# A change to a kernel

A Trainium2 kernel in raw Bass. Each change is traced through the code before it is run; then its result is given, and at the end why.

## The inputs

From the reference program:

~~~python
D_MODEL = 1024
BATCH = 1
SEQ = 256
DEPTH = 2
DEC_BATCH = 8
DEC_SEQ = 8
PAST_LEN = 2048
PAGE_SIZE = 128
POOL_GROUPS = 4
POOL_GROUP_DIM = 128
POOL_WIDTH = POOL_GROUPS * POOL_GROUP_DIM
POOL_WINDOWS = (2, 4, 8, 16)
POOL_BUF = max(POOL_WINDOWS) - 1
POOL_OUT_GROUP = D_MODEL // POOL_GROUPS
CONV_WIDTH = 512
CONV_KERNEL = 31
CONV_BUF = CONV_KERNEL - 1
DN_HEADS = 4
DN_DK = 128
DN_DV = 128
DN_QK = DN_HEADS * DN_DK
DN_V = DN_HEADS * DN_DV
QKV_WIDTH = 2 * DN_QK + DN_V
SHORT_KERNEL = 4
SHORT_BUF = SHORT_KERNEL - 1
CHUNK = 64
N_BRANCH = 3
POOL_OFF = 0
CONV_A_OFF = POOL_OFF + POOL_WIDTH
CONV_B_OFF = CONV_A_OFF + CONV_WIDTH
QKV_OFF = CONV_B_OFF + CONV_WIDTH
Z_OFF = QKV_OFF + QKV_WIDTH
DNA_OFF = Z_OFF + DN_V
DNB_OFF = DNA_OFF + DN_HEADS
GATE_OFF = DNB_OFF + DN_HEADS
IN_COLS = GATE_OFF + N_BRANCH * D_MODEL
D_FF = 2816
N_EXPERTS = 8
TOP_K = 2
D_FF_EXPERT = 1408
N_DENSE = (DEPTH + 1) // 2
N_MOE = DEPTH // 2
DEEPNORM_ALPHA = (2 * DEPTH) ** 0.25
~~~

The reference program's inputs, by name, type and shape:

~~~text
x_prompt: float32 [1, 256, 1024]
x_sample: float32 [8, 8, 1024]
state_pool: float32 [2, 8, 15, 512]
state_conv: float32 [2, 8, 30, 512]
state_qkv_conv: float32 [2, 8, 3, 1536]
state_delta: float32 [2, 8, 4, 128, 128]
w_in: float32 [2, 1024, 6664]
w_pool: float32 [2, 4, 128, 256]
pool_scale: float32 [2, 1024]
w_dw: float32 [2, 31, 512]
b_dw: float32 [2, 512]
conv_ln_g: float32 [2, 512]
conv_ln_b: float32 [2, 512]
w_conv_out: float32 [2, 512, 1024]
w_short: float32 [2, 4, 1536]
a_log: float32 [2, 4]
dt_bias: float32 [2, 4]
dn_norm_g: float32 [2, 128]
w_dn_out: float32 [2, 512, 1024]
w_out: float32 [2, 1024, 1024]
ln1_g: float32 [2, 1024]
ln1_b: float32 [2, 1024]
ffn_wg: float32 [1, 1024, 2816]
ffn_wu: float32 [1, 1024, 2816]
ffn_wd: float32 [1, 2816, 1024]
w_router: float32 [1, 1024, 8]
b_router: float32 [1, 8]
moe_wg: float32 [1, 8, 1024, 1408]
moe_wu: float32 [1, 8, 1024, 1408]
moe_wd: float32 [1, 8, 1408, 1024]
ln2_g: float32 [2, 1024]
ln2_b: float32 [2, 1024]
~~~

## The kernel

This version passes the check below. Parts that the changes do not touch are left out, as marked.

~~~python
import numpy as np
DEPTH, D, SEQ, NSEQ, TS = 2, 1024, 256, 8, 8
T = SEQ + NSEQ * TS
KT = D // 128
H = 4
CK, SK_, PB = 31, 4, 15
CB, SB = CK - 1, SK_ - 1
FT = 11
NE = 8
CAP = 128
ALPHA = (2 * DEPTH) ** 0.25
CHUNK = 64
# ... lines 13 to 16 left out
FUNIT = FT * 128
# ... lines 18 to 22 left out
U_YP = U_G + N_G
# ... lines 24 to 28 left out
NOUT = 6 + 1 + H
FU = 2 * FT + 8
MG, MU, MD = 8, 8, FT
MN = MG + MU + MD
# ... lines 33 to 39 stand in the diff
               ("dn_g", 1), ("ln1_g", 8), ("ln1_b", 8), ("ln2_g", 8), ("ln2_b", 8), ("a_log", 4), ("dt", 4)):
    PAR[_n] = (_at, _w)
    _at += _w
NPAR = _at
CON = {}
_at = 0
# ... lines 46 to 52 stand in the diff
def build(nc, io):
    import concourse.bass as bass
    from concourse import mybir
    from contextlib import ExitStack
# ... lines 57 to 59 left out
    with ctx:
        base = (nc.sbuf_base + 31) // 32 * 32
        def size(shape):
            return (int(np.prod(shape[1:])) * 4 + 31) // 32 * 32
        def lay(at, *plan):
            out = []
            for name, shape, dt in plan:
                assert base + at + size(shape) <= nc.sbuf_usable_end, (name, base + at + size(shape))
                out.append(nc.alloc_sbuf_tensor_at(name, shape, dt, offset=base + at))
# ... lines 69 to 75 stand in the diff
            ("raw", [128, 3, 2, UNIT], f32),
            ("Wh", [128, 3, UNIT], f32r), ("Wl", [128, 3, UNIT], f32r),
            ("wab", [128, KT, 8], f32), ("wrt", [128, KT, NE], f32), ("brt", [128, NE], f32),
            ("sq", [128, 2, T], f32), ("std", [128, T], f32), ("rstd", [128, T], f32),
            ("ab", [128, 3, 8], f32),
            ("sc", [128, 9, 3, 4], f32),
# ... lines 82 to 88 stand in the diff
        (cxp, cxs, pxp, pxs, E1) = lay(EXT, ("cxp", [128, H, CB + SEQ], f32), ("cxs", [128, H, NSEQ, CB + TS], f32),
                                       ("pxp", [128, H, PB + SEQ], f32), ("pxs", [128, H, NSEQ, PB + TS], f32))
        (Ss, E2) = lay(EXT, ("Ss", [128, H, NSEQ, 128], f32))
        (qxp, qxs, qh, qT, kT, vT, Z, S, oT, tp, ts, TEMP) = lay(
# ... lines 93 to 103 left out
        (vblk, _) = lay(E3 - size([1, 2, T]) - 4 * size([1, H, 128]), ("vblk", [64, NSEQ, 128], f32))
        (pw, _) = lay(max(E1, E2), ("pw", [128, 2, PB + SEQ], f32))
# ... lines 106 to 111 left out
        (gexp, _) = lay(HT, ("gexp", [128, NE, 128], f32))
        (mraw, mh, ml, sg1, ACC) = lay(TOP, ("mraw", [128, MRAW, FUNIT], f32), ("mh", [128, MS, FUNIT], f32r),
                                       ("ml", [128, MS, FUNIT], f32r), ("sg1", [128, FUNIT], f32))
        assert ACC == HT + 2 * size([128, FT, T])
        (yh0, yl0, yh1, rk, rc, _) = lay(ACC + size([128, KT, T]), ("yh0", [128, D], f32r), ("yl0", [128, D], f32r),
                                         ("yh1", [128, D], f32r), ("rk", [128, 5, 3, NE], f32), ("rc", [128, 2, 3, NE, NE], f32))
        (yl1, _) = lay(SQAT, ("yl1", [128, D], f32r))
        assert size([1, D]) <= size([1, KT, NE]) + size([1, NE]) + size([1, 2, T]) + size([1, T])
        yh, yl = (yh0, yh1), (yl0, yl1)
        (sqx, _) = lay(sum(size(s) for s in ([1, NCON], [1, DEPTH, NPAR], [1, KT, T])), ("sqx", [128, KT, T], f32))
        XS = sum(size(s) for s in ([1, NCON], [1, DEPTH, NPAR], [1, KT, T]))
        (xeh, xel, xth, xtl, hTh, hTl, PT, Pm, E7) = lay(
            XS, ("xeh", [128, 2, KT, 2 * CAP], f32r), ("xel", [128, KT, 2 * CAP], f32r),
            ("xth", [128, 3, D], f32r), ("xtl", [128, 3, D], f32r),
# ... lines 126 to 131 stand in the diff
        def C(name, rows=128):
            o, w = CON[name]
            return con[0:rows, o:o + w]
        def ones(rows=128, n=128):
            return C("ones", rows).broadcast_to([rows, n])
        def picked(i):
            o, _ = CON["pick"]
# ... lines 139 to 141 left out
        def P(l, name, i=0):
            o, _ = PAR[name]
# ... lines 144 to 148 left out
        xa_in, xb_in, par_in, con_in, qh_in = sem("xa_in"), sem("xb_in"), sem("par_in"), sem("con_in"), sem("qh_in")
        state_in, ss_in, out_done = sem("state_in"), sem("ss_in"), sem("out_done")
        raw_in = [sem(f"raw_in{i}") for i in range(3)]
        w_hi, w_lo, unit_done = sem("w_hi"), sem("w_lo"), sem("unit_done")
        evict_act, evict_dve = sem("evict_act"), sem("evict_dve")
        hist_zero, vch, ach = sem("hist_zero"), sem("vch"), sem("ach")
        qc_done, qt_done, qs_done, sqr_done = sem("qc_done"), sem("qt_done"), sem("qs_done"), sem("sqr_done")
        ssq_done, nrm_root, nrm_inv = sem("ssq_done"), sem("nrm_root"), sem("nrm_inv")
        tails_done = sem("tails_done")
        ab_done, ab_copied, ab_act, ab_dve = sem("ab_done"), sem("ab_copied"), sem("ab_act"), sem("ab_dve")
        glu_done, conv_dve, tap_made, tap_added, z_done, d_made = sem("glu_done"), sem("conv_dve"), sem("tap_made"), sem("tap_added"), sem("z_done"), sem("d_made")
        ln_sum, ln_cent, ln_sq, ln_sqs = sem("ln_sum"), sem("ln_cent"), sem("ln_sq"), sem("ln_sqs")
        ln_std, ln_norm, aff_done, caff_done = sem("ln_std"), sem("ln_norm"), sem("aff_done"), sem("caff_done")
        yp_seen = sem("yp_seen")
        csig, csilu = sem("csig"), sem("csilu")
        split_hi, split_lo = sem("split_hi"), sem("split_lo")
        yp_done, mix_done = sem("yp_done"), sem("mix_done")
        dmm, d_act, d_dve = sem("dmm"), sem("d_act"), sem("d_dve")
        gb_made, dif_made, kdec_made, eg_made = sem("gb_made"), sem("dif_made"), sem("kdec_made"), sem("eg_made")
        arg_made, dec_made, xy0_made = sem("arg_made"), sem("dec_made"), sem("xy0_made")
        s_zero, rms_sq, rms_sum, rms_inv, o_made = sem("s_zero"), sem("rms_sq"), sem("rms_sum"), sem("rms_inv"), sem("o_made")
        vblk_made = sem("vblk_made")
        fraw_in = [sem(f"fraw_in{i}") for i in range(5)]
        f_hi, f_lo, f_done = sem("f_hi"), sem("f_lo"), sem("f_done")
        f_silu, f_uev, f_dev, f_h = sem("f_silu"), sem("f_uev"), sem("f_dev"), sem("f_h")
        f_hhi, f_hlo, acc_init = sem("f_hhi"), sem("f_hlo"), sem("acc_init")
        rt_done, rt_top, rt_exp, gx_made, gb_done, gb_copied = (
            sem("rt_done"), sem("rt_top"), sem("rt_exp"), sem("gx_made"), sem("gb_done"), sem("gb_copied"))
        xsum, asum, fsum, acc_summed = sem("xsum"), sem("asum"), sem("fsum"), sem("acc_summed")
        ab_made, ab_moved, rt_made, rt_moved = sem("ab_made"), sem("ab_moved"), sem("rt_made"), sem("rt_moved")
# ... lines 179 to 186 stand in the diff
        acc_ready = sem("acc_ready")
        block = ctx.enter_context(nc.Block())
        def rows(t):
            return 128 if t < 2 else 64
        def cols(t):
            return slice(128 * t, 128 * t + rows(t))
# ... lines 193 to 252 left out
        def tap_at(l, i, k):
            return (l * (4 - PTAP) + i - PTAP) * CK + k + 1
        def e_range(l):
# ... lines 256 to 266 stand in the diff
        def overflow(eng):
            eng.wait_ge(flag_made, 1)
            return eng.value_load(flag[0:1, 0:1], min_val=0, max_val=1) > 0
# ... lines 270 to 328 left out
        def _(sp):
# ... lines 330 to 336 left out
            def load_experts(l):
                lo, hi = e_range(l)
                with sp.Fori(lo, hi) as e:
                    for i in range(FU):
                        sp.wait_ge(f_lo, e * FU + (i + 1))
                        k = KT if i < 2 * FT else FT
                        if l == 0:
                            o = i * UNIT if i < 2 * FT else 2 * FT * UNIT + (i - 2 * FT) * FUNIT
                            src = io["w_ffn"][bass.ds(e, 1), :, o:o + k * 128].rearrange("e p n -> p (e n)")
                            dst = fraw[:, i % 5, 0:k * 128]
                        else:
# ... lines 348 to 353 left out
                            dst = fraw[:, i % 5, 0:k * 128].rearrange("p (k n) -> p k n", n=128)
                        sp.dma_start(dst, src).then_inc(fraw_in[i % 5], 16)
            sp.dma_start(X[:, 0:4, :], io["x"][:, 0:4, :]).then_inc(xa_in, 16)
            for l in range(DEPTH):
# ... lines 358 to 365 left out
                if l == 0:
                    for dst, src in ((con[:, :], io["con"]), (wrt[:, :, :], io["w_router"]), (brt[:, :], io["b_router"])):
                        sp.dma_start(dst, src).then_inc(con_in, 16)
                for dst, src in ((wab[:, :, :], io["w_ab"][l]), (cxs[:, :, :, :], io["st_conv"][l]),
                                 (pxs[:, :, :, :], io["st_pool"][l])):
                    sp.dma_start(dst, src).then_inc(state_in, 16)
                for b in range(2, NB):
                    load_block(l, b)
                    if b == (U_G + 20) // 2:
# ... lines 375 to 377 left out
                        for dst, src in ((io["o_conv_p"][l], cxp[:, :, SEQ:]), (io["o_conv_s"][l], cxs[:, :, :, :]),
                                         (io["o_pool_p"][l], pxp[:, :, SEQ:]), (io["o_pool_s"][l], pxs[:, :, :, :]),
                                         (io["o_qkv_p"][l], tp[:, :, :]), (io["o_qkv_s"][l], ts[:, :, :, :])):
                            sp.dma_start(dst, src).then_inc(out_done, 16)
# ... lines 382 to 396 left out
                else:
                    for n in range(MT):
                        if n >= MRAW:
                            sp.wait_ge(*m_rest(n - MRAW))
                        e, i = divmod(n, MN)
                        o = min(i, MG + MU) * FUNIT + max(i - MG - MU, 0) * D
                        sp.dma_start(mraw[:, n % MRAW, 0:mwidth(i)], io["w_moe"][e, :, o:o + mwidth(i)])\
                            .then_inc(m_raw[n % MRAW], 16)
                    with sp.If(overflow(sp)):
                        sp.wait_ge(m_acc, 4 * NE)
                        load_experts(l)
            for m in range(0, KT, 2):
                sp.wait_ge(aff_done, shifts(DEPTH, 1) - KT + m + 2)
                sp.dma_start(io["y"][:, m:m + 2, :], X[:, m:m + 2, :]).then_inc(out_done, 16)
            sp.wait_ge(out_done, (NOUT * DEPTH + KT // 2) * 16)
        @block.gpsimd
        def _(pool):
            def expert_rests(l):
                with pool.Fori(*e_range(l)) as e:
                    for i in range(FU):
                        w = UNIT if i < 2 * FT else FUNIT
                        pool.wait_ge(f_hi, e * FU + (i + 1))
                        pool.tensor_tensor(fl[:, i % 3, 0:w], fraw[:, i % 5, 0:w],
                                           fh[:, i % 3, 0:w].bitcast(f32), ALU.subtract).then_inc(f_lo, 1)
            def sums(ready, n0, done, d0):
                for m in range(1, KT):
# ... lines 423 to 425 left out
                    pool.tensor_tensor(rstd[:, :], acc[:, 0, :] if m == 1 else rstd[:, :], acc[:, m, :], ALU.add)\
                        .then_inc(done, 1)
                pool.wait_ge(done, d0 + KT - 1)
            def tap(l, i, k):
                if k == 0:
                    return
                n = tap_at(l, i, k)
# ... lines 433 to 438 stand in the diff
                    pool.wait_ge(split_lo, x_split(l))
                for z in (cxp[:, :, 0:CB], pxp[:, :, 0:PB], qxp[:, :, 0:SB], ab[:, :, :]):
                    pool.memset(z, 0.0).then_inc(hist_zero, 1)
                for kind, x in STEPS:
                    if kind == "ptap":
                        tap(l, *x)
                    elif kind == "unit" and x > U_WO:
                        m = x - U_WO
                        pool.wait_ge(*evicted(l, FIRST[x]))
                        if m > 1:
                            pool.wait_ge(xsum, l * (KT - 1) + m - 1)
                        pool.tensor_tensor(rstd[:, :], X[:, 0, :] if m == 1 else rstd[:, :], X[:, m, :], ALU.add)\
                            .then_inc(xsum, 1)
                if l == 0:
# ... lines 453 to 465 stand in the diff
                        sums(f_dev, 8 + 8 * (1 + NE), fsum, 0)
                pool.sem_inc(acc_summed, 1)
        @block.scalar
        def _(act):
# ... lines 470 to 474 left out
            def head(n):
# ... lines 476 to 482 left out
                act.activation(Wh[:, n % 3, :], raw[:, b % 3, u % 2, :], ACT.Copy).then_inc(w_hi, 1)
            def unit(l, u):
# ... lines 485 to 489 left out
                if u < U_AB:
# ... lines 491 to 501 left out
                    act.activation(ts[:, u, :, :], sa[:, :, TS - SB:TS], ACT.Copy).then_inc(tails_done, 1)
                    act.activation(qxp[:, u % 2, SB:], pr, ACT.Copy)
                    act.activation(qxs[:, u % 2, :, SB:], sa, ACT.Copy).then_inc(evict_act, 1)
                elif u < U_POOL:
                    i = (u - U_AB) // 2
                    if (u - U_AB) % 2 == 0:
                        act.activation(cxp[:, i, CB:], pr, ACT.Copy, scale=0.5)
                        act.activation(cxs[:, i, :, CB:], sa, ACT.Copy, scale=0.5).then_inc(evict_act, 1)
# ... lines 510 to 513 left out
                elif u < U_Z:
                    act.activation(pxp[:, u - U_POOL, PB:], pr, ACT.Copy)
                    act.activation(pxs[:, u - U_POOL, :, PB:], sa, ACT.Copy).then_inc(evict_act, 1)
# ... lines 517 to 538 left out
            def tap(l, i, k):
# ... lines 540 to 545 left out
                dst = cacc[:, i, :] if k == 0 else G[:, 20 + n % 4, :]
# ... lines 547 to 557 left out
            def qact(l, i):
                dst = (qT, kT, vT)[i // 4][:, i % 4, :]
# ... lines 560 to 562 left out
                act.activation(yb[:, i % 2, :], dst, ACT.Tanh, scale=0.5).then_inc(qt_done, 1)
                if i < 8:
# ... lines 565 to 567 left out
                    act.activation(sq[:, i % 2, :], dst, ACT.Square).then_inc(sqr_done, 1)
# ... lines 569 to 639 left out
            def delta(l, t, name):
# ... lines 641 to 668 left out
                elif name == "NT":
                    act.activation(NT[0:r, :, 0:r], b4[0:r], ACT.Copy).then_inc(inc, 1)
                elif name == "u":
                    if t < 2:
                        act.activation(uu[:, :, :], b4, ACT.Copy).then_inc(inc, 1)
                    else:
                        act.activation(uu[:, :, 0:r], b4, ACT.Copy).then_inc(inc, 1)
                elif name == "w":
                    act.activation(wT[:, :, 0:r], b4, ACT.Copy).then_inc(inc, 1)
                elif name == "v":
                    act.activation(vn[0:r, :, :], b[0:r, :].rearrange("p (h n) -> p h n", h=H), ACT.Copy).then_inc(inc, 1)
# ... lines 680 to 691 left out
            def rms(l, h):
                act.wait_ge(o_made, l * 4 + h + 1)
                act.activation(Xh[:, 4 + h, :], oT[:, h, :], ACT.Copy).then_inc(split_hi, 1)
            def mix(l, m):
                act.wait_ge(mix_done, l * 8 + m + 1)
                act.activation(Mh[:, m, :], G[:, m, :], ACT.Copy).then_inc(split_hi, 1)
            def fhead(e, i):
# ... lines 699 to 701 left out
                act.activation(fh[:, i % 3, 0:w], fraw[:, i % 5, 0:w], ACT.Copy).then_inc(f_hi, 1)
            def ffn(l):
                lo, hi = e_range(l)
                def hhead(e, j):
# ... lines 706 to 709 left out
                    act.activation(Hh[:, j, :], hf[:, j % 2, :], ACT.Copy).then_inc(f_hhi, 1)
# ... lines 711 to 731 left out
            def router(l):
                act.wait_ge(rt_made, 1)
                act.activation(std[0:8, :], PS[6][0:8, 0:T], ACT.Copy).then_inc(rt_moved, 1)
# ... lines 735 to 741 left out
            def mhead(n):
                w = mwidth(n % MN)
                act.wait_ge(*m_loaded(n))
                if n >= MS:
                    act.wait_ge(m_done, n - MS + 1)
                act.activation(mh[:, n % MS, 0:w], mraw[:, n % MRAW, 0:w], ACT.Copy).then_inc(m_hi, 1)
            def experts():
# ... lines 749 to 756 left out
                mhead(3)
                for n in range(6):
                    act.wait_ge(m_g, n + 1)
# ... lines 760 to 770 stand in the diff
                        act.wait_ge(m_sc, 8 * (e // 2))
                    for c in range(2):
                        act.activation(yh[e % 2][:, 512 * c:512 * c + 512], PS[6 + c][:, :], ACT.Copy, scale=gslot[:, e:e + 1])\
                            .then_inc(m_yhi, 1)
                for n in range(MT):
                    e, i = divmod(n, MN)
                    if i == 0 and e:
# ... lines 778 to 798 stand in the diff
                            act.activation(hTh[:, 4 * c:4 * c + k, :],
# ... lines 800 to 806 stand in the diff
                    act.wait_ge(xa_in if m < 4 else xb_in, 16)
                act.activation(Xh[:, m, :], X[:, m, :], ACT.Copy).then_inc(split_hi, 1)
                if m % 4 == 3:
                    head(m // 4)
            for l in range(DEPTH):
# ... lines 812 to 840 left out
                else:
                    router(l)
                    experts()
                    with act.If(overflow(act)):
                        act.wait_ge(m_acc, 4 * NE)
                        for m in range(KT):
                            act.activation(Xh[:, m, :], X[:, m, :], ACT.Copy).then_inc(split_hi, 1)
# ... lines 848 to 851 left out
        def _(pe):
# ... lines 853 to 856 left out
            def part(l, u, p):
# ... lines 858 to 862 left out
                if u < U_YP or u >= U_WO:
                    xh, xl = (Xh, Xl) if u < U_YP else (Mh, Ml)
                    if p == 0:
                        bank_free(pe, l, g)
                    for k in (2 * p, 2 * p + 1):
                        if u == 0:
                            pe.wait_ge(split_lo, x_split(l) - KT + k + 1)
# ... lines 870 to 1083 left out
            def experts():
# ... lines 1085 to 1090 left out
                for s in range(3):
                    ins = pe.matmul(PS[7][:, 32:40], ones(rows(s)), rk[0:rows(s), 3, s, :], start=(s == 0), stop=(s == 2))
                ins.then_inc(pos_done, 1)
                def gather(bank, src, pair, n):
                    for k in range(2):
                        f = 256 * n + 128 * k
                        for t in range(3):
                            ins = pe.matmul(bank[:, 256 * k:256 * k + 256], src[0:rows(t), t, f:f + 128],
# ... lines 1099 to 1116 stand in the diff
                    for j in range(2):
                        for t in range(3):
                            ins = pe.transpose(PS[3 + j][:, cols(t)], Pm[0:rows(t), e // 2 % 2, t, j, :].bitcast(f32),
                                               C("ident", rows(t))[:, 0:rows(t)])
                    ins.then_inc(m_pt, 1)
# ... lines 1122 to 1128 stand in the diff
                    o = PS[6 + m % 2][:, 0:T]
                    for j in range(2):
                        pe.matmul(o, yl[j][:, c], PT[:, j, :], start=(j == 0), stop=False)
                        ins = pe.matmul(o, yh[j][:, c], PT[:, j, :], start=False, stop=(j == 1))
                    ins.then_inc(m_sc, 1)
                def wide(n, banks, w, xh, xl, first, last):
                    pe.wait_ge(*m_rest(n))
                    for c in range(len(banks)):
                        v = min(512, w - 512 * c)
                        o = banks[c][:, 0:v]
                        s = slice(512 * c, 512 * c + v)
                        pe.matmul(o, xl, mh[:, n % MS, s], start=first, stop=False)
# ... lines 1141 to 1146 stand in the diff
                    if n >= 2:
                        pe.wait_ge(xt_dve, n - 1 if n < 4 else 6)
                    gather(PS[(7, 6, 0, 1, 2, 3, 4, 5)[n]], xth if n < 4 else xtl, 0, n % 4)
                for e in range(NE):
                    h = slice(CAP * (e % 2), CAP * (e % 2) + CAP)
                    if e <= NE - 2:
                        pe.wait_ge(m_xea, XA0 + 2 * e)
                        pe.wait_ge(m_xev, XV0 + 2 * e)
# ... lines 1155 to 1198 stand in the diff
                        wide(e * MN + MG + MU + k, PS[6:8], D, hTh[:, k, :], hTl[:, k, :], k == 0, k == MD - 1)
                for m in range(8):
                    scatter(NE // 2 - 1, m)
            def ffn(l):
                lo, hi = e_range(l)
                with pe.Fori(lo, hi) as e:
                    for i in range(FU):
# ... lines 1206 to 1215 left out
                        n, xh, xl = (KT, Xh, Xl) if i < 2 * FT else (FT, Hh, Hl)
# ... lines 1217 to 1251 left out
        def _(dve):
# ... lines 1253 to 1261 left out
            def qconv(l, i):
                dst = (qT, kT, vT)[i // 4][:, i % 4, :]
# ... lines 1264 to 1281 left out
            def qact(l, i):
                dst = (qT, kT, vT)[i // 4][:, i % 4, :]
# ... lines 1284 to 1287 left out
            def glu(l, i):
# ... lines 1289 to 1291 left out
                dve.scalar_tensor_tensor(out=cxs[:, i, :, CB:], in0=seqs(std[:, SEQ:T]), scalar=1.0,
                                         in1=cxs[:, i, :, CB:], op0=ALU.add, op1=ALU.mult).then_inc(glu_done, 1)
            def z_silu(l, i):
                dve.wait_ge(*evicted(l, U_Z + i))
                dve.scalar_tensor_tensor(out=Z[:, i, :], in0=sq[:, i % 2, :], scalar=1.0, in1=Z[:, i, :],
                                         op0=ALU.add, op1=ALU.mult).then_inc(z_done, 1)
# ... lines 1298 to 1426 left out
            def delta(l, t, name):
# ... lines 1428 to 1440 left out
                if name[0] == "n":
                    i = int(name[1])
                    dst = (qT if i < 4 else kT)[:, i % 4, :]
# ... lines 1444 to 1487 left out
                elif name == "A":
                    link(dve.tensor_tensor(decT[0:r, :, 0:r], decT[0:r, :, 0:r], over(C("cum_" + p, r), H), ALU.mult))
                    dve.wait_ge(*read(l, 0, "n3"))
                    dst = eg[:, :, :] if t < 2 else wT[:, :, 64:128]
# ... lines 1492 to 1496 left out
                    link(dve.tensor_tensor(XX[0:r, :, 0:r], XX[0:r, :, 0:r], over(C("ident", r)[:, 0:r], H), ALU.add))
                    dve.wait_ge(*read(l, t, "NT"))
                    link(dve.tensor_tensor(YY[0:r, :, 0:r], NT[0:r, :, 0:r], lev(0, "lev0t"), ALU.mult))
                    dve.tensor_tensor(YY[0:r, :, 0:r], YY[0:r, :, 0:r], over(C("ident", r)[:, 0:r], H), ALU.add)\
# ... lines 1501 to 1551 left out
            def wrest(n):
# ... lines 1553 to 1557 left out
                dve.tensor_tensor(Wl[:, n % 3, :], raw[:, b % 3, u % 2, :],
                                  Wh[:, n % 3, :].bitcast(f32), ALU.subtract).then_inc(w_lo, 1)
            def part(l, u, p):
# ... lines 1561 to 1564 left out
                for m in (2 * p, 2 * p + 1):
                    dve.wait_ge(*evicted(l, FIRST[U_YP] + m))
                    dve.scalar_tensor_tensor(out=G[:, m, :], in0=G[:, m, :], scalar=1.0, in1=yb[:, m % 2, :],
                                             op0=ALU.add, op1=ALU.mult).then_inc(yp_done, 1)
            def branch(l, u, gate0, last_branch):
# ... lines 1570 to 1572 left out
                for i in range(2):
                    g = FIRST[u] + i
                    m = 2 * (u - (U_YD if last_branch else U_YC)) + i
                    dve.scalar_tensor_tensor(out=tt[:, i, :], in0=G[:, gate0 + m, :], scalar=1.0, in1=gbank(l, g)[:, 0:T],
                                             op0=ALU.add, op1=ALU.mult).then_inc(evict_dve, 1)
# ... lines 1578 to 1583 left out
            def mix(l, m):
                dve.wait_ge(split_hi, split(l, "m", m))
                dve.tensor_tensor(Ml[:, m, :], G[:, m, :], Mh[:, m, :].bitcast(f32), ALU.subtract).then_inc(split_lo, 1)
            def unit(l, u):
# ... lines 1588 to 1593 left out
                elif u >= U_WO:
                    m = u - U_WO
                    dve.wait_ge(unit_done, l * NU + u + 1)
                    dve.scalar_tensor_tensor(out=X[:, m, :], in0=X[:, m, :], scalar=2 * ALPHA, in1=gbank(l, FIRST[u])[:, 0:T],
                                             op0=ALU.mult, op1=ALU.add).then_inc(evict_dve, 1)
            def ffn(l):
                lo, hi = e_range(l)
                def rest(e, j):
                    dve.wait_ge(f_hhi, e * FT + (j + 1))
                    dve.tensor_tensor(Hl[:, j, :], hf[:, j % 2, :], Hh[:, j, :].bitcast(f32), ALU.subtract).then_inc(f_hlo, 1)
                dve.wait_ge(acc_init, 1 if l == 0 else 3)
                with dve.Fori(lo, hi) as e:
# ... lines 1606 to 1619 left out
                    for m in range(8):
                        dve.wait_ge(f_done, e * FU + (3 + 2 * FT + m + 1))
                        dve.wait_ge(f_dev, e * 8 + (m + 1))
                        dve.tensor_tensor(acc[:, m, :], acc[:, m, :], PS[(2 * FT + m) % 6][:, 0:T], ALU.add).then_inc(f_dev, 1)
                dve.wait_ge(f_dev, 8 + 8 * hi)
            def router(l):
# ... lines 1626 to 1643 left out
                dve.tensor_tensor(ex, lg, mx.broadcast_to([128, 3, NE]), ALU.subtract).then_inc(rt_top, 1)
            def gate_weights():
# ... lines 1646 to 1651 left out
                ins = dve.tensor_tensor(gate[:, :, 0:NE], ex, den.broadcast_to([128, 3, NE]), ALU.mult)
                ins.then_inc(gate_made, 1)
                dve.wait_ge(gate_made, 1)
            def gates_everywhere():
                for t in range(3):
                    if t:
# ... lines 1658 to 1673 stand in the diff
                    link(dve.tensor_tensor(posm[0:r, t, 0:NE], PS[7][0:r, 8 * t:8 * t + 8], rk[0:r, 3, t, :], ALU.mult))
                    link(dve.tensor_scalar(posm[0:r, t, 0:NE], posm[0:r, t, 0:NE], 1.0, None, ALU.subtract))
                link(dve.tensor_reduce(rk[:, 1, 0, 0:1], PS[7][:, 32:40], AX.X, ALU.max))
                dve.tensor_scalar(flag[:, :], rk[:, 1, 0, 0:1], CAP + 0.5, None, ALU.is_gt).then_inc(flag_made, 1)
                def places(e):
                    for t in range(3):
# ... lines 1680 to 1689 stand in the diff
                        s = slice(512 * c, 512 * c + 512)
                        dve.scalar_tensor_tensor(out=yl[e % 2][:, s], in0=PS[6 + c][:, :], scalar=gslot[:, e:e + 1],
                                                 in1=yh[e % 2][:, s].bitcast(f32), op0=ALU.mult, op1=ALU.subtract).then_inc(m_ylo, 1)
                def add(pair, m):
                    dve.wait_ge(m_sc, 8 * pair + m + 1)
                    dve.tensor_tensor(acc[:, m, :], acc[:, m, :], PS[6 + m % 2][:, 0:T], ALU.add).then_inc(m_acc, 1)
                places(0)
                places(1)
                for q in range(6):
# ... lines 1699 to 1701 left out
                    dve.tensor_tensor(xtl[0:rows(t), t, s], PS[q][0:rows(t), :], xth[0:rows(t), t, s].bitcast(f32),
                                      ALU.subtract).then_inc(xt_dve, 1)
                gate_weights()
                for n in (6, 7):
                    dve.wait_ge(m_g, n + 1)
                    dve.tensor_copy(xel[:, 2 * n - 8:2 * n - 6, :], PS[n - 2][:, :].rearrange("p (k n) -> p k n", k=2))\
                        .then_inc(m_xev, 1)
                acc_start(l)
                dve.wait_ge(acc_init, 2)
                for n in range(MT):
# ... lines 1712 to 1742 stand in the diff
                dve.wait_ge(m_acc, 4 * NE)
            for m in range(KT):
                dve.wait_ge(split_hi, m + 1)
                dve.tensor_tensor(Xl[:, m, :], X[:, m, :], Xh[:, m, :].bitcast(f32), ALU.subtract).then_inc(split_lo, 1)
# ... lines 1747 to 1749 left out
            for l in range(DEPTH):
# ... lines 1751 to 1794 left out
                else:
                    router(l)
                    experts(l)
                    with dve.If(overflow(dve)):
                        dve.wait_ge(asum, 2 * (KT - 1))
# ... lines 1800 to 1808 left out
def _constants():
    i, j = np.arange(128)[:, None], np.arange(128)[None, :]
    out = np.zeros((128, NCON), np.float32)
    def put(name, a):
        o, w = CON[name]
        out[:a.shape[0], o:o + w] = a.reshape(a.shape[0], w)
    put("ident", (i == j).astype(np.float32))
    put("ones", np.ones((128, 1), np.float32))
    put("pick", np.tile((np.arange(15) == 7).astype(np.float32), (128, 1)))
    for p, n, c in (("p", 128, CHUNK), ("s", 64, TS)):
        a, b = i[:n], j[:, :n]
        same = a // c == b // c
        put("cum_" + p, (same & (a <= b)).astype(np.float32))
        put("blk_" + p, same.astype(np.float32))
        put("strict_" + p, (same & (a > b)).astype(np.float32))
        put("ind_" + p, (a // c == np.arange(8)[None]).astype(np.float32))
    lev = [((i >> (s + 1)) == (j >> (s + 1))) & ((i >> s) & 1 == 1) & ((j >> s) & 1 == 0) for s in range(6)]
    put("lev", np.stack(lev, 1).astype(np.float32))
# ... lines 1827 to 1832 stand in the diff
def _tiles(a):
    return np.moveaxis(a.reshape(a.shape[:-1] + (-1, 128)), -1, 0)
def kernel(**inputs):
# ... lines 1836 to 1838 left out
    a = {k: np.asarray(v) for k, v in inputs.items()}
# ... lines 1840 to 1908 left out
~~~

## The check

Each version is built for the chip and then run in the instruction-level simulator with its race detector on. The run must end, and the outputs must be finite and agree with the reference within bounds. A version can fail by a data race, a semaphore race, a deadlock, NaN or inf, wrong values, a read of memory that it has not written, or a refusal by the build. The simulator fills memory that was never written with NaN and refuses most reads of bytes that still belong to an earlier tile. The race detector takes semaphore waits and drains, with what follows from them, as order. Queue order serves between TensorE's matmuls and transposes, except in the row-tile case below; on another engine it does not order a compute instruction's write after an earlier compute instruction's read, whatever the distance. It also counts as data races, when nothing orders them, two engines on one PSUM bank and 32-partition quadrant, reads included; two matmuls from different row tiles of one tiling mode into one bank and quadrant; and two Pool instructions in which different Q7 cores both read or both write the same 16 partitions, the cores being counted from each operand's start partition. A wait on an engine's compute instruction covers its earlier compute instructions. Most reads of SBUF or PSUM bytes last written under another tensor's name are refused, padding included.

## Change 1, to the kernel above

~~~diff
--- before.py
+++ after.py
@@ -33,7 +33,6 @@
 MT = NE * MN
 MRAW, MS = 7, 4
 SCAT = 3
-MPOOL = (3, 6, 9, 12, 19, 22, 25)
 PAR = {}
 _at = 0
 for _n, _w in (("w_dw", 4 * CK), ("b_dw", 4), ("cg", 4), ("cb", 4), ("w_short", 12 * SK_), ("pscale", 8),
@@ -46,7 +45,7 @@
 for _n, _w in (("ident", 128), ("ones", 1), ("pick", 15), ("cum_p", 128), ("blk_p", 128), ("strict_p", 128), ("cum_s", 64),
                ("blk_s", 64), ("strict_s", 64), ("ind_p", 8), ("ind_s", 8), ("lev", 6 * 128), ("lev0t", 128),
                ("invcnt", 64), ("before", 64),
-               ("upto", 128), ("slot", 128)):
+               ("upto", 128), ("slot", 128), ("tok", 3)):
     CON[_n] = (_at, _w)
     _at += _w
 NCON = _at
@@ -69,7 +68,7 @@
                 at += size(shape)
             return out + [at]
         (con, par, X, Xh, Xl, raw, Wh, Wl, wab, wrt, brt, sq, std, rstd, ab, sc, gs, tmp3, gate, posm,
-         gslot, flag, warm, TOP) = lay(
+         gslot, flag, warm, row, TOP) = lay(
             0, ("con", [128, NCON], f32), ("par", [128, DEPTH, NPAR], f32),
             ("X", [128, KT, T], f32),
             ("Xh", [128, KT, T], f32r), ("Xl", [128, KT, T], f32r),
@@ -82,7 +81,8 @@
             ("gs", [128, 4, 8], f32),
             ("tmp3", [128, 3, 3, 4], f32),
             ("gate", [128, 3, NE + 1], f32), ("posm", [128, 3, NE + 1], f32),
-            ("gslot", [128, NE], f32), ("flag", [128, 1], mybir.dt.int32), ("warm", [1, 1], f32))
+            ("gslot", [128, NE], f32), ("flag", [128, 1], mybir.dt.int32), ("warm", [1, 1], f32),
+            ("row", [128, NE], mybir.dt.int32))
         SQAT = sum(size(s) for s in ([1, NCON], [1, DEPTH, NPAR], [1, KT, T], [1, KT, T], [1, KT, T], [1, 3, 2, UNIT],
                                      [1, 3, UNIT], [1, 3, UNIT], [1, KT, 8]))
         (G, EXT) = lay(TOP, ("G", [128, 24, T], f32))
@@ -126,6 +126,8 @@
             ("hTh", [128, FT, CAP], f32r), ("hTl", [128, FT, CAP], f32r),
             ("PT", [CAP, 2, T], f32r), ("Pm", [128, 2, 3, 2, CAP], f32r))
         assert E7 <= XS + 2 * size([1, KT, T]) + 12 * UNIT * 4
+        (xg, xs, _) = lay(XS + size([1, 2, KT, 2 * CAP]) + size([1, KT, 2 * CAP]), ("xg", [128, 3, D], f32), ("xs", [128, 3, D], f32))
+        x_tok = nc.dram_tensor("x_tok", (T + 1, D), f32).ap()
         PS = [ctx.enter_context(nc.psum_tensor(f"ps{i}", [128, 512], f32)) for i in range(8)]
         def sem(name):
             return ctx.enter_context(nc.semaphore(name))
@@ -179,8 +181,10 @@
         pos_done, flag_made, gate_made = sem("pos_done"), sem("flag_made"), sem("gate_made")
         xt_mm, xt_act, xt_dve = sem("xt_mm"), sem("xt_act"), sem("xt_dve")
         m_raw = [sem(f"m_raw{i}") for i in range(MRAW)]
-        m_hi, m_lop, m_lod, m_done = sem("m_hi"), sem("m_lop"), sem("m_lod"), sem("m_done")
-        m_p, m_pt, m_ptc, m_gs = sem("m_p"), sem("m_pt"), sem("m_ptc"), sem("m_gs")
+        m_hi, m_lo, m_done, m_up = sem("m_hi"), sem("m_lo"), sem("m_done"), sem("m_up")
+        m_p, m_pt, m_ptc, m_gs, m_gsc, m_row = sem("m_p"), sem("m_pt"), sem("m_ptc"), sem("m_gs"), sem("m_gsc"), sem("m_row")
+        tok_zero, tok_sum, tok_out = sem("tok_zero"), sem("tok_sum"), sem("tok_out")
+        xg_in = [sem(f"xg_in{j}") for j in range(2)]
         m_g, m_xea, m_xev = sem("m_g"), sem("m_xea"), sem("m_xev")
         m_silu, m_h, m_t, m_thi, m_tlo = sem("m_silu"), sem("m_h"), sem("m_t"), sem("m_thi"), sem("m_tlo")
         m_yhi, m_ylo, m_sc, m_acc = sem("m_yhi"), sem("m_ylo"), sem("m_sc"), sem("m_acc")
@@ -256,11 +260,8 @@
             return (0, 2) if l == 0 else (2, 2 + NE)
         def mwidth(i):
             return FUNIT if i < MG + MU else D
-        def pooled(n):
-            return n % MN in MPOOL
         def m_rest(n):
-            mine = pooled(n)
-            return (m_lop if mine else m_lod), sum(pooled(v) == mine for v in range(n + 1))
+            return m_lo, n + 1
         def m_loaded(n):
             return m_raw[n % MRAW], (n // MRAW + 1) * 16
         XA0, XV0 = 6, 2
@@ -433,6 +434,28 @@
                 pool.wait_ge(tap_made, n)
                 pool.wait_ge(tap_added, n - 1)
                 pool.tensor_tensor(cacc[:, i, :], cacc[:, i, :], G[:, 20 + n % 4, :], ALU.add).then_inc(tap_added, 1)
+            def token_rows():
+                pool.wait_ge(m_g, 8)
+                pool.memset(xg[64:65, 2, :], 0.0).then_inc(tok_zero, 1)
+                for t in range(3):
+                    r = rows(t)
+                    pool.tensor_tensor(xs[0:r, t, :], xtl[0:r, t, :].bitcast(f32), xth[0:r, t, :].bitcast(f32),
+                                       ALU.add).then_inc(tok_sum, 1)
+                pool.wait_ge(tok_zero, 1)
+                pool.dma_start(x_tok[0:1, :], xg[64:65, 2, :]).then_inc(tok_out, 16)
+                for t in range(3):
+                    pool.wait_ge(tok_sum, t + 1)
+                    pool.dma_start(x_tok[1 + 128 * t:1 + 128 * t + rows(t), :], xs[0:rows(t), t, :])\
+                        .then_inc(tok_out, 16)
+                pool.wait_ge(tok_out, 64)
+            def fetch(pair):
+                pool.wait_ge(m_row, pair)
+                if pair > 1:
+                    pool.wait_ge(m_g, 8 + 2 * (2 * pair - 2))
+                for j in range(2):
+                    pool.indirect_dma_start(xg[:, j, :], None, x_tok[:, :],
+                                            bass.IndirectOffsetOnAxis(ap=row[:, 2 * pair + j:2 * pair + j + 1], axis=0))\
+                        .then_inc(xg_in[j], 16)
             pool.sem_inc(f_lo, 5)
             for l in range(DEPTH):
                 if l:
@@ -453,13 +476,9 @@
                     expert_rests(l)
                     sums(f_dev, 8 + 8, asum, 0)
                 else:
-                    for n in range(MT):
-                        if not pooled(n):
-                            continue
-                        w = mwidth(n % MN)
-                        pool.wait_ge(m_hi, n + 1)
-                        pool.tensor_tensor(ml[:, n % MS, 0:w], mraw[:, n % MRAW, 0:w],
-                                           mh[:, n % MS, 0:w].bitcast(f32), ALU.subtract).then_inc(m_lop, 1)
+                    token_rows()
+                    for pair in range(1, NE // 2):
+                        fetch(pair)
                     sums(m_acc, 4 * NE - 8, asum, KT - 1)
                     with pool.If(overflow(pool)):
                         expert_rests(l)
@@ -760,11 +779,10 @@
                     dst = xeh[:, 0, 2 * n:2 * n + 2, :] if n < 4 else xel[:, 2 * n - 8:2 * n - 6, :]
                     act.activation(dst, PS[(7, 6, 0, 1, 2, 3)[n]][:, :].rearrange("p (k n) -> p k n", k=2), ACT.Copy)\
                         .then_inc(m_xea, 1)
-                def gathered(e, n):
-                    act.wait_ge(m_g, 8 + 4 * e + n + 1)
-                    dst = xel[:, 2 * n:2 * n + 2, :] if e % 2 else xeh[:, (e // 2 + 1) % 2, 2 * n:2 * n + 2, :]
-                    act.activation(dst, PS[(7, 6, 0, 1)[n]][:, :].rearrange("p (k n) -> p k n", k=2), ACT.Copy)\
-                        .then_inc(m_xea, 1)
+                def turned(e, n):
+                    act.wait_ge(m_g, 8 + 2 * e + n + 1)
+                    act.activation(xeh[:, 0, 4 * n:4 * n + 4, CAP * (e % 2):CAP * (e % 2) + CAP],
+                                   PS[n][:, :].rearrange("p (k n) -> p k n", k=4), ACT.Copy).then_inc(m_xea, 1)
                 def y_head(e):
                     act.wait_ge(m_done, (e + 1) * MN)
                     if e >= 2:
@@ -778,21 +796,20 @@
                         y_head(e - 1)
                     if n and n + 3 < MT:
                         mhead(n + 3)
+                    if (i == 4 and e == 0) or (i == 7 and e % 2 == 0 and e < NE - 2):
+                        p = 0 if i == 4 else e // 2 + 1
+                        act.wait_ge(m_gs, p + 1)
+                        act.activation(gslot[:, 2 * p:2 * p + 2], PS[3][:, 0:4:2], ACT.Copy).then_inc(m_gsc, 1)
                     if i == MG - 1:
                         act.wait_ge(m_done, e * MN + MG)
                         for c in range(3):
                             w = min(512, FUNIT - 512 * c)
                             act.activation(sg1[:, 512 * c:512 * c + w], PS[c][:, 0:w], ACT.Silu).then_inc(m_silu, 1)
-                    if i == 4 and e % 2 == 0:
-                        act.wait_ge(m_gs, e // 2 + 1)
-                        act.activation(gslot[:, e:e + 2], PS[3][:, 0:2], ACT.Copy).then_inc(m_ptc, 1)
                     if i == 4 and e % 2:
                         act.wait_ge(m_pt, e // 2 + 1)
                         for j in range(2):
                             act.activation(PT[:, j, :], PS[3 + j][:, 0:T], ACT.Copy).then_inc(m_ptc, 1)
                     if i == MG + MU - 1:
-                        if e < NE - 2:
-                            gathered(e, 0)
                         for c in range(3):
                             k = min(4, FT - 4 * c)
                             act.wait_ge(m_t, e * 3 + (c + 1))
@@ -800,7 +817,8 @@
                                            PS[3 + c][:, 0:128 * k].rearrange("p (k n) -> p k n", k=k), ACT.Copy)\
                                 .then_inc(m_thi, 1)
                         if e < NE - 2:
-                            gathered(e, 2)
+                            turned(e, 0)
+                            turned(e, 1)
                 y_head(NE - 1)
             for m in range(KT):
                 if m % 4 == 0:
@@ -1099,18 +1117,24 @@
                                             Pm[0:rows(t), pair % 2, t, :, :].rearrange("p a n -> p (a n)"),
                                             start=(t == 0), stop=(t == 2))
                     ins.then_inc(m_g, 1)
-                def gather_next(e, n):
-                    gather(PS[(7, 6, 0, 1)[n]], xtl if e % 2 else xth, e // 2 + 1, n)
-                def slots(e):
+                def turn_next(e, n):
+                    for k in range(4):
+                        f = 512 * n + 128 * k
+                        ins = pe.transpose(PS[n][:, 128 * k:128 * k + 128], xg[:, e % 2, f:f + 128], C("ident"))
+                    ins.then_inc(m_g, 1)
+                def slots(e, p):
                     if e:
                         pe.wait_ge(m_tlo, 3 * e)
-                    pe.wait_ge(m_p, e + 2)
-                    if not e:
+                    pe.wait_ge(m_p, 2 * p + 2)
+                    if p < 2:
                         pe.wait_ge(gate_made, 1)
+                    if p == 1:
+                        pe.wait_ge(m_gsc, 1)
                     for j in range(2):
+                        i = 2 * p + j
                         for t in range(3):
-                            ins = pe.matmul(PS[3][:, j:j + 1], Pm[0:rows(t), e // 2 % 2, t, j, :].bitcast(f32),
-                                            gate[0:rows(t), t, e + j:e + j + 1], start=(t == 0), stop=(t == 2))
+                            ins = pe.matmul(PS[3][:, 2 * j:2 * j + 2], Pm[0:rows(t), p % 2, t, j, :].bitcast(f32),
+                                            gate[0:rows(t), t, i:NE + 1:NE - i], start=(t == 0), stop=(t == 2))
                     ins.then_inc(m_gs, 1)
                 def places_turned(e):
                     pe.wait_ge(m_tlo, 3 * e)
@@ -1122,7 +1146,7 @@
                 def scatter(pair, m):
                     if m == 0:
                         pe.wait_ge(m_ylo, 4 * pair + 4)
-                        pe.wait_ge(m_ptc, 3 * pair + 3)
+                        pe.wait_ge(m_ptc, 2 * pair + 2)
                     elif m > 1:
                         pe.wait_ge(m_acc, 8 * pair + m - 1)
                     c = slice(128 * m, 128 * m + 128)
@@ -1141,6 +1165,22 @@
                         pe.matmul(o, xh, ml[:, n % MS, s], start=False, stop=False)
                         ins = pe.matmul(o, xh, mh[:, n % MS, s], start=False, stop=last)
                     ins.then_inc(m_done, 1)
+                def last_up(e, rows_, xs):
+                    for k in rows_:
+                        pe.wait_ge(*m_rest(e * MN + MG + k))
+                    for c in range(3):
+                        v = min(512, FUNIT - 512 * c)
+                        o = PS[3 + c][:, 0:v]
+                        s = slice(512 * c, 512 * c + v)
+                        for k in rows_:
+                            n, (xh, xl) = e * MN + MG + k, xs(k)
+                            pe.matmul(o, xl, mh[:, n % MS, s], start=False, stop=False)
+                            pe.matmul(o, xh, ml[:, n % MS, s], start=False, stop=False)
+                            ins = pe.matmul(o, xh, mh[:, n % MS, s], start=False, stop=(k == MU - 1))
+                            if c == 2:
+                                ins.then_inc(m_done, 1)
+                        if c < 2:
+                            ins.then_inc(m_up, 1)
                 pe.wait_ge(m_p, 2)
                 pe.wait_ge(xt_act, 6)
                 for n in range(8):
@@ -1155,44 +1195,42 @@
                     if e:
                         pe.wait_ge(m_silu, e * 3)
                     def fed(k):
-                        return xeh[:, e // 2 % 2, k, h], xel[:, k, h]
+                        return xeh[:, 0, k, h], xel[:, k, h]
                     for k in range(8 + SCAT):
                         if k < MG:
                             wide(e * MN + k, PS[0:3], FUNIT, *fed(k), k == 0, k == MG - 1)
                         else:
-                            if k == MG:
-                                pe.wait_ge(m_ptc, 3 * (e // 2) + (3 if e % 2 else 1))
+                            if k == MG and e % 2:
+                                pe.wait_ge(m_ptc, 2 * (e // 2) + 2)
+                            elif k == MG and e < NE - 2:
+                                pe.wait_ge(m_gsc, e // 2 + 2)
+                                pe.wait_ge(m_row, e // 2 + 1)
                             wide(e * MN + k, PS[3:6], FUNIT, *fed(k - MG), k == MG, False)
-                        if k == 2:
-                            if e % 2:
-                                places_turned(e)
-                            else:
-                                slots(e)
+                        if k == 2 and e % 2:
+                            places_turned(e)
+                        if k == 2 and e == 0:
+                            slots(0, 0)
+                        if k == 6 and e % 2 == 0 and e < NE - 2:
+                            slots(e, e // 2 + 1)
                         if k >= SCAT and e and e % 2 == 0:
                             scatter(e // 2 - 1, k - SCAT)
-                    for k in range(SCAT, MU):
-                        wide(e * MN + MG + k, PS[3:6], FUNIT, *fed(k), False, k == MU - 1)
-                    if e < NE - 2:
-                        pe.wait_ge(m_p, 2 * (e // 2) + 4)
-                        pe.wait_ge(m_ylo, 2 * e)
-                        pe.wait_ge(m_acc, 8 * (e // 2))
-                        gather_next(e, 0)
-                        gather_next(e, 1)
+                    for k in range(SCAT, MU - 2):
+                        wide(e * MN + MG + k, PS[3:6], FUNIT, *fed(k), False, False)
+                    last_up(e, (MU - 2, MU - 1), fed)
                     for c in range(3):
+                        if c == 2 and e < NE - 2:
+                            pe.wait_ge(m_silu, e * 3 + 3)
+                            pe.wait_ge(xg_in[e % 2], 16 * (e // 2 + 1))
+                            turn_next(e, 0)
                         pe.wait_ge(m_h, e * 3 + (c + 1))
                         for k in range(4 * c, min(4 * c + 4, FT)):
                             ins = pe.transpose(PS[3 + c][:, 128 * (k % 4):128 * (k % 4) + 128], sg1[:, 128 * k:128 * k + 128],
                                                C("ident"))
                         ins.then_inc(m_t, 1)
                     if e < NE - 2:
-                        pe.wait_ge(m_silu, e * 3 + 3)
-                        gather_next(e, 2)
-                        gather_next(e, 3)
-                        pe.wait_ge(m_xea, XA0 + 2 * e + 1)
-                        pe.wait_ge(m_xev, XV0 + 2 * e + 1)
-                    else:
-                        pe.wait_ge(m_ylo, 2 * e)
-                        pe.wait_ge(m_acc, 8 * (e // 2))
+                        turn_next(e, 1)
+                    pe.wait_ge(m_ylo, 2 * e)
+                    pe.wait_ge(m_acc, 8 * (e // 2))
                     for k in range(MD):
                         if k % 4 == 0:
                             pe.wait_ge(m_tlo, e * 3 + (k // 4 + 1))
@@ -1658,16 +1696,14 @@
                         dve.wait_ge(gb_done, 2 * t)
                     dve.tensor_copy(gexp[:, :, :], along(gate[:, t, 0:NE], 128)).then_inc(gx_made, 1)
             def mlo(n):
-                if pooled(n):
-                    return
                 w = mwidth(n % MN)
                 dve.wait_ge(m_hi, n + 1)
                 dve.tensor_tensor(ml[:, n % MS, 0:w], mraw[:, n % MRAW, 0:w],
-                                  mh[:, n % MS, 0:w].bitcast(f32), ALU.subtract).then_inc(m_lod, 1)
+                                  mh[:, n % MS, 0:w].bitcast(f32), ALU.subtract).then_inc(m_lo, 1)
             def experts(l):
                 mlo(2)
                 dve.wait_ge(pos_done, 1)
-                dve.memset(gate[:, :, NE:], 0.0)
+                dve.tensor_copy(gate[:, :, NE], C("tok"))
                 link(dve.memset(posm[:, :, :], -1.0))
                 for t in range(3):
                     r = rows(t)
@@ -1680,10 +1716,14 @@
                         ins = dve.tensor_scalar(Pm[:, e // 2 % 2, t, e % 2, :], C("slot"), posm[:, t, e:e + 1], None,
                                                 ALU.is_equal)
                     ins.then_inc(m_p, 1)
-                def gathered(e, n):
-                    dve.wait_ge(m_g, 8 + 4 * e + n + 1)
-                    dst = xel[:, 2 * n:2 * n + 2, :] if e % 2 else xeh[:, (e // 2 + 1) % 2, 2 * n:2 * n + 2, :]
-                    dve.tensor_copy(dst, PS[(7, 6, 0, 1)[n]][:, :].rearrange("p (k n) -> p k n", k=2)).then_inc(m_xev, 1)
+                def turned(e, n):
+                    dve.wait_ge(m_xea, XA0 + 2 * e + n + 1)
+                    own = slice(CAP * (e % 2), CAP * (e % 2) + CAP)
+                    dve.tensor_tensor(xel[:, 4 * n:4 * n + 4, own], PS[n][:, :].rearrange("p (k n) -> p k n", k=4),
+                                      xeh[:, 0, 4 * n:4 * n + 4, own].bitcast(f32), ALU.subtract).then_inc(m_xev, 1)
+                def slot_rows(p):
+                    dve.wait_ge(m_gsc, p + 1)
+                    dve.tensor_copy(row[:, 2 * p:2 * p + 2], PS[3][:, 1:4:2]).then_inc(m_row, 1)
                 def y_rest(e):
                     for c in range(2):
                         dve.wait_ge(m_yhi, 2 * e + c + 1)
@@ -1712,31 +1752,37 @@
                     e, i = divmod(n, MN)
                     if i == 0 and e:
                         y_rest(e - 1)
-                    if n + 3 < MT:
+                    if n + 3 < MT and i != MG + MU - 1:
                         mlo(n + 3)
                     if SCAT <= i < SCAT + 8 and e and e % 2 == 0:
                         add(e // 2 - 1, i - SCAT)
-                    if i in (5, 7) and e % 2 == 0 and e < NE - 2:
+                    if i in (3, 4) and e % 2 == 0 and e < NE - 2:
                         if e:
                             dve.wait_ge(m_pt, e // 2)
-                        places(e + 2 + (i - 5) // 2)
+                        places(e + 2 + i - 3)
+                    if i == 7 and e % 2 == 0 and e < NE - 2:
+                        slot_rows(e // 2 + 1)
                     if i == MG + MU - 1:
                         dve.wait_ge(m_silu, e * 3 + 3)
-                        dve.wait_ge(m_done, e * MN + MG + MU)
                         for c in range(3):
+                            if c < 2:
+                                dve.wait_ge(m_up, 2 * e + c + 1)
+                            else:
+                                dve.wait_ge(m_done, e * MN + MG + MU)
                             w = min(512, FUNIT - 512 * c)
                             s = slice(512 * c, 512 * c + w)
                             dve.tensor_tensor(sg1[:, s], sg1[:, s], PS[3 + c][:, 0:w], ALU.mult).then_inc(m_h, 1)
-                        if e < NE - 2:
-                            gathered(e, 1)
                         for c in range(3):
+                            if c == 1:
+                                mlo(n + 3)
                             k = min(4, FT - 4 * c)
                             dve.wait_ge(m_thi, e * 3 + (c + 1))
                             dve.tensor_tensor(hTl[:, 4 * c:4 * c + k, :],
                                               PS[3 + c][:, 0:128 * k].rearrange("p (k n) -> p k n", k=k),
                                               hTh[:, 4 * c:4 * c + k, :].bitcast(f32), ALU.subtract).then_inc(m_tlo, 1)
                         if e < NE - 2:
-                            gathered(e, 3)
+                            turned(e, 0)
+                            turned(e, 1)
                 y_rest(NE - 1)
                 for m in range(8):
                     add(NE // 2 - 1, m)
@@ -1827,6 +1873,7 @@
     put("lev0t", lev[0].T.astype(np.float32))
     put("invcnt", np.tile(np.concatenate([1.0 / np.minimum(np.arange(16) + 1, w) for w in WINDOWS]).astype(np.float32), (128, 1)))
     put("upto", (i <= j).astype(np.float32))
+    put("tok", i + 128 * np.arange(3)[None, :] + 1)
     put("slot", np.tile(np.arange(128, dtype=np.float32), (128, 1)))
     put("before", np.tile((np.arange(NE)[None, :] < np.arange(NE)[:, None]).astype(np.float32).ravel(), (128, 1)))
     return out
~~~

### Trace

1. Hunks in order.
- `MPOOL`/`pooled` go; all `mlo` move to DVE on one semaphore `m_lo`.
- New constant `tok` (3 columns), new `row` int32 [128,8].
- New `xg`, `xs` [128,3,D], laid after `xeh`, `xel`; DRAM `x_tok` (321, D).
- New semaphores `m_up`, `m_gsc`, `m_row`, `tok_*`, `xg_in`.
- Pool: `token_rows`, `fetch`.
- ACT: `turned` reads PS[0], PS[1]; `gslot` copy moves to i=4 (e=0) and i=7.
- PE: `turn_next`, `slots(e,p)` two columns wide, `last_up`, new `m_ptc` counts.
- DVE: `gate[:,:,NE]` takes `tok`; `turned`, `slot_rows`; `places` at i=3,4.

2. Layout. `xeh` is 2·8·256·4 = 16384 B, `xel` 8192 B. `xg` (12288 B) therefore lies exactly on `xth`, and `xs` on `xtl`. `row` adds 32 B and `tok` 12 B of data, before `size` rounds `con` up to 32; the space total cannot be formed.

3. `token_rows` and aliasing. Can the memset of `xg[64:65,2,:]` hit a live `xth`? `pool.wait_ge(m_g, 8)` puts all eight first gathers before it, and DVE's `xtl` writes come earlier through `xt_dve` 6. The t=2 add reads rows 0:64, not 64. The adds write `xs` over `xtl` element for element, reading bytes still written as `xtl`. `tok_out` 64 means all four DMAs landed, so the adds are done before `fetch` overwrites `xth`. The memset starts at partition 64, a quadrant start. Counted from each operand's start, core 0 writes partition 64 of `xg`; the adds write `xs`, different bytes, and core 4 writes 64-79 there. The check's wording on "different Q7 cores both write the same 16 partitions" could cover this pair, as no wait lies between the memset and the t=0 add; for t=0 and t=1 the add reads `xth[64,t]`, not `xth[64,2]`, so no byte is shared. A residual doubt.

4. `fetch`. pair 1: waits `m_row` 1. pair 2: `m_g` ≥ 8+2·2 = 12, the end of `turn_next(1,1)`, so both `xg[:,0]` and `xg[:,1]` have been read. pair 3: 16, after e=3. One DMA per `xg_in[j]` is in flight; PE waits 16·(e//2+1): e=0→16, e=2→32, e=4→48. Empty slots give row 0, the zero row, which is written. Repeated indices are on the source side. `row` columns 2..7 are written by `slot_rows(1..3)` before `m_row`.

5. `slots`. The rhs `gate[.., i:NE+1:NE-i]`: i=0 step 8 gives {0,8}; i=7 step 1 gives {7,8}; i=3 step 5 gives {3,8}. Output columns 0,2 are gates, 1,3 token rows, matching `0:4:2` and `1:4:2`. The j=1 start clears bits only after j=0 finished. Token values up to 320 with one-hot `Pm` in f32 are exact. The `tok` copy precedes `gate_made` on DVE, which covers it.

6. PS[3] order, e=0. `slots(0,0)` at k=2 → `m_gs` 1 → ACT i=4 copy → `m_gsc` 1. `slots(0,1)` at k=6 waits `m_p` 4 and `m_gsc` 1 → `m_gs` 2 → ACT i=7 → `m_gsc` 2 → DVE `slot_rows(1)` waits `m_gsc` p+1 = 2 → `m_row` 1. PE at k=8 waits `m_gsc` 2, `m_row` 1. For e=2: p=2, `m_tlo` 6 frees PS[3] from e=1; `m_gsc` 3, `m_row` 2 match. For e=6 no `slots`: PE at k=8 writes PS[3:6] last read by `hTl` of e=5; PE waited `m_tlo` e·3+3 at k=8 of e=5's down loop, which closes it.

7. Deadlock? DVE reaches `places(3)` at i=4 after `mlo(7)`, needing `mhead(7)` at ACT i=4, which needs `m_done` 4 (PE k=3, before k=6). ACT i=7: `mhead(10)` needs `m_done` 7 (k=6), then `m_gs`. DVE i=7: `mlo(10)`, then `slot_rows`; `mlo(8)` was done at i=5. `last_up` needs rows 14, 15, made at i=11,12; `mhead(18)` needs `m_done` 15, raised in c=2, and DVE defers `mlo(18)` until after `m_h` and c=0. For e=2, `places` at i=3 waits `m_pt` 1, done in e=1; `add(0,1)` at i=4 needs scatter at PE k=4. No cycle appears.

8. `Pm` reuse. `places(4)` at e=2 writes `Pm[:,0]`; last readers are `places_turned(1)` (`m_pt` 1) and earlier `slots(0,0)`, covered. For e=0, `places(2)` writes `Pm[:,1]`, fresh. `places_turned(3)` reads `Pm[:,1]`, overwritten at e=4 after `m_pt` 2.

9. `last_up` against DVE. DVE reads PS[3] after `m_up` 2e+1 while PE writes PS[4]; different banks. `m_done` gets two increments in c=2, keeping 27 per expert. Row 14's `mh` slot is freed by the c=2, k=6 matmul, its last use. `ins` in c<2 carries only `m_up`. PE's c=0 transposes write PS[3] after `m_h`.

10. `turn_next` into PS[0], PS[1]. Silu reads are covered by `m_silu` e·3+3. ACT `turned(e,n)` waits `m_g` 8+2e+n+1: e=0→9,10; e=5→19,20. DVE reads the bank after `m_xea` 6+2e+n+1. Expert e+1 overwrites PS[0:3] after `m_xea` 6+2(e+1), `m_xev` 2+2(e+1), valid to e+1 = 6, which needs 18 and 14, the totals. Expert 7 uses data from `turned(5)`, covered by those. `xeh[:,0,:,half]` and `xel` half e%2 are overwritten after `m_g`, which follows expert e's last up matmul; the other half is untouched. The writes are f32r-typed from ACT and DVE, as `Xl` is; both operands start at partition 0 with one PSUM input.

11. `xg` as transpose source is f32, written under `xg` by the gather across all 128 partitions, columns 0:D of slots 0 and 1. High and low are re-split from hi+lo, restoring x to near f32 precision.

12. `gslot`. ACT writes columns 2p:2p+2 before `y_head` of those experts on ACT; DVE `y_rest` follows `m_yhi`. ACT's own read as `scale`: `y_head(e)` waits `m_done`, and PE waited `m_gsc` before; for p=0 at `slots(0,1)`. Ordered by transitivity.

13. `m_ptc` now counts two per pair: scatter(pair) waits 2·pair+2; odd e waits 2(e//2)+2. PT overwrite at e=3 follows `m_pt` 2, after scatter(0) in PE order. PS[6:8] down writes wait `m_ylo` 2e and `m_acc`; for e=0 the first gathers' banks 7, 6 are covered by `m_xea` 6.

14. Removed Pool block carried only `m_hi` waits. `sums(m_acc, 24, ...)` follows fetch(3), which needs `m_row` 3 at e=4; no cycle. `x_tok` and `tok_out` are used once. Whether the builder accepts the f32→int32 PSUM copy and the indirect call's form the Trainium skill does not say.

15. Weighing. No certain fault is found. The riskiest new access is the gather overwriting `xg` on top of `xth` and on earlier fetched rows, closed by `pool.wait_ge(tok_out, 64)` and `pool.wait_ge(m_g, 8 + 2 * (2 * pair - 2))`. The residual risks are the Q7 core rule of step 3 and a build refusal. The forecast is a pass.

Verdict before the run: it passes the check (chance of passing: 62 in 100).

### Result

The version failed with a data race.

~~~text
RaceCondition: Serialization hazard (Pool instruction with Q7 core 0 writing SBUF partitions 64-79 then Pool instruction with Q7 core 4 writing SBUF partitions 64-79): the earlier instruction is Pool instruction #275 and engine Pool is only synchronized with Pool instructions through #274 when the current instruction issues; two Q7 cores both reading, or both writing, the same 16 SBUF partitions at the same time can corrupt data and hang the Pool engine (seen on trn2 hardware). Make the Pool engine wait for the earlier instruction's completion before it issues the current one.
Earlier instruction:
I-2039 :  PL Memset wait:S[m_g]>=8 out=[dt.float32@xg_137_set+198656:[[3072, 1], [1, 1024]]] mode=Const constant=0  update:S[tok_zero]++1
Current instruction:
I-2040 :  PL TensorTensor out=[dt.float32@xs_138_set:[[3072, 128], [1, 1024]]] in=[dt.float32@xtl_132_set:[[3072, 128], [1, 1024]], dt.float32@xth_131_set:[[3072, 128], [1, 1024]]] op=AluOpType.add  update:S[tok_sum]++1
~~~

## Trying a fix

Step 3 left this pair as a residual doubt: Pool #275, the `tok_zero` memset starting at partition 64, puts core 0 on partitions 64-79, where core 4 of the first `xs` add also writes. A wait on `tok_zero` before the adds must order them; the present one follows all three.

~~~diff
--- before.py
+++ after.py
@@ -438,9 +438,9 @@
                 pool.wait_ge(m_g, 8)
                 pool.memset(xg[64:65, 2, :], 0.0).then_inc(tok_zero, 1)
+                pool.wait_ge(tok_zero, 1)
                 for t in range(3):
                     r = rows(t)
                     pool.tensor_tensor(xs[0:r, t, :], xtl[0:r, t, :].bitcast(f32), xth[0:r, t, :].bitcast(f32),
                                        ALU.add).then_inc(tok_sum, 1)
-                pool.wait_ge(tok_zero, 1)
                 pool.dma_start(x_tok[0:1, :], xg[64:65, 2, :]).then_inc(tok_out, 16)
                 for t in range(3):
~~~

The memset now completes before the t=0 add issues, and the DMA of the zero row stays ordered behind the same wait. The three adds all start at partition 0, so each core keeps its own partitions. No count or space total changes, and the wait depends only on the memset, so no cycle arises. The remaining risk is a fault hidden so far in the indirect gathers, the token rows or the shared use of `PS[3]`. A pass is likely. Chance of passing: 82 in 100.

The patched version passed the check.

The run confirms that waiting on `tok_zero` before the adds ends the reported hazard, and no second fault shows; the patched version was not run on a chip. The patch cures the fault with the one wait moved up. It gives up only the overlap of the memset with the adds. Nothing else of the change is undone, and the adds, all starting at partition 0, show no other place to mend.

## Why change 1 failed

The deciding rule comes from the check's text: two Pool instructions with no order between them, in which different Q7 cores both write the same 16 partitions, race, whether or not a byte is shared. The Trainium skill, GPSIMD Engine Reference, confirms that consecutive Pool instructions are no barrier between cores. Before the change the first Pool operations of this branch were the `ml` subtractions, whose operands all start at partition 0, so each core kept to its own partitions.

The trace in hindsight. Step 3 had every fact that the rule needs, and even named the rule, but discounted it with "so no byte is shared. A residual doubt." The check's text names "the same 16 partitions", not bytes, so those facts met the rule in full.

Step 15 carried the error forward with "No certain fault is found" and ranked the gather into `xg` as riskiest. No wait orders the memset before the first add, which called for a forecast of failure; the patched version needed only that order.

The counts in steps 4, 6, 10 and 13 hold on recount (12 and 16; 9, 10, 19, 20; 18 and 14).

To carry over. When a change adds a Pool instruction with an operand that starts at another partition than those of other Pool instructions, map each operand to Q7 cores from its start partition and compare the instruction with every Pool instruction that no wait orders against it, by 16-partition group, not by byte. Where two different cores both write or both read one group, a wait that covers the earlier instruction, or a drain, must stand between the two; a wait on a later Pool compute instruction covers an earlier Pool compute instruction too.
